# A change to a kernel

A Trainium2 kernel in Tile. Each change is traced through the code before it is run; then its result is given, and at the end why.

## The inputs

From the reference program:

~~~python
D_MODEL = 2048
BATCH = 1
SEQ = 256
DEPTH = 1
HEAD_DIM = 128
N_ATTN_HEADS = 8
ATTN_WIDTH = N_ATTN_HEADS * HEAD_DIM
N_CONV_GROUPS = 8
CONV_CH = N_CONV_GROUPS * HEAD_DIM
MIX_WIDTH = ATTN_WIDTH + CONV_CH
IN_COLS = 3 * ATTN_WIDTH + 2 * CONV_CH
CONV_K = 31
MOBA_BLOCK = 256
MOBA_TOPK = 3
Q_CHUNK = 128
D_FF = -(-8 * D_MODEL // (3 * 256)) * 256
N_MOD = 6
RMS_EPS = 1e-6
LN_EPS = 1e-5
NEG_INF = -1e30
CHUNK = 64
N_META = 16
D_ATTN = D_MODEL // 2
ATTN_HEADS = D_ATTN // HEAD_DIM
POOL_WINDOWS = (2, 4, 8, 16)
N_POOL_GROUPS = len(POOL_WINDOWS)
D_POOL = D_MODEL // 2
POOL_GROUP_DIM = D_POOL // N_POOL_GROUPS
D_FF_2 = 11 * D_MODEL // 4
CONV_WIDTH = 3
Q_BLOCK = 128
EPS = 1e-6
SPLIT_SIZES = (D_ATTN, D_ATTN, D_ATTN, ATTN_HEADS, D_POOL, D_MODEL, D_MODEL)
SPLIT_IDX = tuple(int(i) for i in np.cumsum(SPLIT_SIZES)[:-1])
D_IN = sum(SPLIT_SIZES)
F_OFF = 3 * D_ATTN
_drawn_inputs = setup_inputs
def setup_inputs(seed=0):
    out = dict(first_inputs(seed))
    for name, value in second_inputs(seed + 1).items():
        if name != "x":
            out[name + "_2"] = value
    return out
def setup_inputs(seed=0):
    import zlib
    import numpy as np
    out = dict(_drawn_inputs(seed))
    spreads = {}
    factors = {'mix_pre_g': 7.378,
     'mix_post_g': 7.185,
     'conv_b': 4.908,
     'conv_ln_g': 7.377,
     'conv_ln_b': 8.0,
     'ffn_pre_g': 5.957,
     'ffn_post_g': 7.903,
     'mix_pre_g_2': 3.217,
     'mix_post_g_2': 11.642,
     'ffn_pre_g_2': 9.057,
     'ffn_conv_b_2': 21.383,
     'ffn_post_g_2': 65.15}
    for name, (base, spread) in spreads.items():
        noise = np.random.default_rng([zlib.crc32(name.encode()), seed]).standard_normal(out[name].shape)
        drawn = base * np.exp(spread * noise) if base else spread * noise
        out[name] = __import__('jax').numpy.asarray(drawn.astype(out[name].dtype))
    for name, factor in factors.items():
        out[name] = (out[name] * factor).astype(out[name].dtype)
    return out
~~~

## The kernel

This version passes the check below. Parts that the changes do not touch are left out, as marked.

~~~python
from contextlib import ExitStack
import concourse.bass as bass
import concourse.tile as tile
from concourse import mybir
from concourse._compat import with_exitstack
F32 = mybir.dt.float32
FR = mybir.dt.float32r
BF = mybir.dt.bfloat16
AF = mybir.ActivationFunctionType
ALU = mybir.AluOpType
AX = mybir.AxisListType
D = 2048
KT = D // 128
S = 256
H = 8
HD = 128
CK = 31
DFF = 5632
FT = DFF // 128
NM = 16
L2 = NM + S
SCALE = HD ** -0.5
RMS_EPS = 1e-6
LN_EPS = 1e-5
NEG = -1e30
KO1 = 6
KO2 = 6
QKB = 3.6
WOB = 2.9
THIRDS = ((0, 4), (4, 8), (8, 11))
def _columns(spec):
    off, at = 0, {}
    for name, n in spec:
        at[name] = slice(off, off + n)
        off += n
    return at, off
C1, NC1 = _columns((
    ("ident", 128), ("ada_b", 96), ("mix_pre", 16), ("mix_post", 16),
))
C2, NC2 = _columns((
    ("mask", L2), ("conv_w", 8 * CK), ("conv_b", 8), ("ln_g", 8), ("ln_b", 8),
    ("ffn_pre", 16), ("ffn_post", 16),
    ("mix_pre_2", 16), ("mix_post_2", 16), ("ffn_pre_2", 16),
    ("bq", 8), ("bk", 8), ("bv", 8), ("bu", 8), ("bga", 16), ("bgp", 16), ("bf", 1),
    ("pool_scale", 8), ("conv_w_2", 3 * 88), ("conv_b_2", 88), ("meta_last", 32), ("meta_mask", NM),
))
@with_exitstack
def tile_two_blocks(ctx: ExitStack, tc: tile.TileContext, x, c, col1, col2, meta_t, ada, w_in_ko, w_in_t,
                    w_v, w_out_1, ffn_ko_1, ffn_half_1, ffn_up_1, ffn_dn_1, w_in_ko_2, w_f_2, w_in_t_2, pool_w_2,
                    w_gates_2, w_po_2, w_out_2, post_rows_2, ffn_ko_2, ffn_up_2, ffn_dn_2, out):
    nc = tc.nc
    cst = ctx.enter_context(tc.tile_pool(name="cst", bufs=1))
    slab = ctx.enter_context(tc.tile_pool(name="slab", bufs=1))
    wp = ctx.enter_context(tc.tile_pool(name="wp", bufs=4))
    tp = ctx.enter_context(tc.tile_pool(name="tp", bufs=4))
    sp = ctx.enter_context(tc.tile_pool(name="sp", bufs=4))
    ps = ctx.enter_context(tc.tile_pool(name="ps", bufs=1, space=bass.MemoryType.PSUM))
    V, A, PE = nc.vector, nc.scalar, nc.tensor
    def acc():
        return ps.tile([128, 512], F32, name="acc", tag="acc", bufs=6)
    def small_ps():
        return ps.tile([128, 512], F32, name="sps", tag="sps", bufs=2)
    def tmp():
        return tp.tile([128, 512], F32, name="tmp", tag="tmp")
    def col(n=2):
        return sp.tile([128, n], F32, name=f"col{n}", tag=f"col{n}")
    def take(tag):
        return slab.tile([128, 4352], F32, name=tag, tag=tag)
    def view(t, k, n, off=0):
        return t[:, off:off + k * n].rearrange("p (k n) -> p k n", n=n)
    def raw(src, n):
        t = wp.tile([128, 2048], F32, name="raw", tag="raw")
        nc.sync.dma_start(t[:, :n], src)
        return t
    def split(src, n):
        hi = wp.tile([128, 1024], FR, name="whi", tag="whi", bufs=3)
        lo = wp.tile([128, 1024], FR, name="wlo", tag="wlo", bufs=3)
        A.copy(hi[:, :n], src)
        V.tensor_sub(lo[:, :n], src, hi[:, :n].bitcast(F32))
        return hi, lo
    def split_act(hi, lo, src):
        A.copy(hi.bitcast(FR), src)
        V.tensor_sub(lo.bitcast(FR), src, hi)
    def mm3(o, wh, wl, xh, xl, start, stop):
        PE.matmul(o, lhsT=wh, rhs=xh, start=start, stop=False)
        PE.matmul(o, lhsT=wh, rhs=xl, start=False, stop=False)
        PE.matmul(o, lhsT=wl, rhs=xh, start=False, stop=stop)
    bgq, debt = [], [0.0]
    def later(cost, f):
        bgq.append((cost, f))
    def bg(us):
        debt[0] = min(debt[0] + us, us) if not bgq else debt[0] + us
        while bgq and debt[0] > 0:
            cost, f = bgq.pop(0)
            debt[0] -= cost
            f()
    def bg_all():
        while bgq:
            bgq.pop(0)[1]()
        debt[0] = 0.0
    def gemm_t(o, src, xh, xl, k0=0, nk=16):
        r = raw(src, nk * 128)
        for h in range(0, nk, 8):
            hi, lo = split(r[:, h * 128:(h + 8) * 128], 1024)
            for i in range(8):
                k = k0 + h + i
                s = slice(i * 128, i * 128 + 128)
                mm3(o, hi[:, s], lo[:, s], xh(k), xl(k), h + i == 0, h + i == nk - 1)
    def gemm_t32(o, src, x):
        r = raw(src, 2048)
        for k in range(KT):
            PE.matmul(o, lhsT=r[:, k * 128:k * 128 + 128], rhs=x[:, k], start=k == 0, stop=k == KT - 1)
    def gemm_n(o0, o1, src, xh, xl, ks, start, stop):
        r = raw(src, 2048)
        for h in range(2):
            hi, lo = split(r[:, h * 1024:(h + 1) * 1024], 1024)
            for i in range(2):
                k = ks[2 * h + i]
                s = slice(i * 512, i * 512 + 512)
                st = start and h + i == 0
                sp_ = stop and h == 1 and i == 1
                for t, o in ((0, o0), (1, o1)):
                    q = slice(t * 128, t * 128 + 128)
                    PE.matmul(o, lhsT=xh(k)[:, q], rhs=hi[:, s], start=st, stop=False)
                    PE.matmul(o, lhsT=xh(k)[:, q], rhs=lo[:, s], start=False, stop=False)
                    PE.matmul(o, lhsT=xl(k)[:, q], rhs=hi[:, s], start=False, stop=sp_)
    k1 = cst.tile([128, NC1], F32, name="k1")
    k2 = cst.tile([128, NC2], F32, name="k2")
    X = cst.tile([128, 2, D], F32, name="X")
    cb = cst.tile([128, D], F32, name="cb")
    ones = cst.tile([128, 128], F32, name="ones")
    mean_c = cst.tile([128, 128], F32, name="mean_c")
    mhalf = cst.tile([128, 16], F32, name="mhalf")
    junk_v = cst.tile([128, 512], BF, name="junk_v")
    junk_a = cst.tile([128, 512], BF, name="junk_a")
    hm = cst.tile([128, KT, NM], F32, name="hm")
    crow = wp.tile([128, 2048], F32, name="raw", tag="raw")
    nc.sync.dma_start(crow[0:1], c)
    nc.sync.dma_start(k1, col1)
    for t in range(2):
        for h in range(2):
            nc.sync.dma_start(X[:, t, h * 1024:(h + 1) * 1024], x[t, :, h * 1024:(h + 1) * 1024])
    V.memset(ones, 1.0)
# ... lines 144 to 146 left out
    def kc(name):
        return k1[:, C1[name]] if name in C1 else k2[:, C2[name]]
    ada_b = kc("ada_b").rearrange("p (m k) -> p m k", k=16)
    def rsqrt(o, ss, n, eps):
        m = col(16)
        w = ss.shape[1]
        V.tensor_scalar(m[:, :w], ss, 1.0 / n, eps, op0=ALU.mult, op1=ALU.add)
        nc.gpsimd.tensor_tensor(o, m[:, :w], mhalf[:, :w], op=ALU.pow)
    def diag(rs):
        d = tp.tile([128, 2, 128], F32, name="diag", tag="diag", bufs=2)
        for t in range(2):
            V.tensor_scalar(d[:, t], ident, rs[:, t:t + 1], None, op0=ALU.mult)
        return d
    def sumsq_x(ss):
        for t in range(2):
            for q in range(4):
                A.activation(junk_a, X[:, t, q * 512:(q + 1) * 512], AF.Square, accum_out=ss[:, t, q:q + 1])
    def rstd_of(ss, n=D):
        s2, rs = col(2), col(2)
        V.tensor_reduce(s2, ss, axis=AX.X, op=ALU.add)
        rsqrt(rs, s2, n, RMS_EPS)
        return rs
    def ss_tile():
        return sp.tile([128, 2, 4], F32, name="ss4", tag="ss4")
    def norm_t(d, k):
        p = small_ps()
        for t in range(2):
            PE.matmul(p[:, t * 128:t * 128 + 128], lhsT=X[:, t, k * 128:k * 128 + 128], rhs=d[:, t],
                      start=True, stop=True)
        return p[:, :256]
    def ada_acc(m, k, o):
        r = raw(ada[m, k], 2048)
        for q in range(4):
            s = slice(q * 512, q * 512 + 512)
            V.scalar_tensor_tensor(junk_v, r[:, s], 1.0, cb[:, s], op0=ALU.mult, op1=ALU.mult,
                                   accum_out=o[:, q:q + 1])
    def scale_shift(msc, msh, gname, k, s):
        a = sp.tile([128, 2, 4], F32, name="ada4", tag="ada4")
        def end():
            ada_acc(msh, k, a[:, 1])
            r = col(2)
            V.tensor_reduce(r, a, axis=AX.X, op=ALU.add)
            V.tensor_add(s[:, 1:2], r[:, 1:2], ada_b[:, msh, k:k + 1])
            V.tensor_add(r[:, 0:1], r[:, 0:1], ada_b[:, msc, k:k + 1])
            V.scalar_tensor_tensor(s[:, 0:1], r[:, 0:1], 1.0, kc(gname)[:, k:k + 1], op0=ALU.add, op1=ALU.mult)
        return (lambda: ada_acc(msc, k, a[:, 0])), end
    def scsh():
        return sp.tile([128, 2], F32, name="scsh", tag="scsh", bufs=18)
    def gain_rows(G, m, post):
        ga = sp.tile([128, KT, 4], F32, name="gacc", tag="gacc", bufs=1)
        gc = sp.tile([128, KT], F32, name="gcol", tag="gcol", bufs=1)
        def one(k):
            ada_acc(m, k, ga[:, k])
        def chunk(q):
            s = slice(4 * q, 4 * q + 4)
            V.tensor_reduce(gc[:, s], ga[:, s], axis=AX.X, op=ALU.add)
            V.tensor_add(gc[:, s], gc[:, s], ada_b[:, m, s])
            V.tensor_mul(gc[:, s], gc[:, s], kc(post)[:, s])
            rows_from(G, gc, q)
        for q in range(4):
            for k in range(4 * q, 4 * q + 4):
                later(2.5, lambda k=k: one(k))
            later(1.2, lambda q=q: chunk(q))
    def rows_from(G, gc, q):
        d4 = tmp()
        for i in range(4):
            V.tensor_scalar(d4[:, i * 128:i * 128 + 128], ident, gc[:, 4 * q + i:4 * q + i + 1], None, op0=ALU.mult)
        p = small_ps()
        PE.matmul(p, lhsT=ones, rhs=d4, start=True, stop=True)
        A.copy(G[:, q * 512:(q + 1) * 512], p)
    def residual(yg, ssy):
        rs = rstd_of(ssy)
        ssx = ss_tile()
        for t in range(2):
            for q in range(4):
                s = slice(q * 512, q * 512 + 512)
                V.scalar_tensor_tensor(X[:, t, s], yg[:, t, s], rs[:, t:t + 1], X[:, t, s],
                                       op0=ALU.mult, op1=ALU.add)
                A.activation(junk_a, X[:, t, s], AF.Square, accum_out=ssx[:, t, q:q + 1])
        return ssx
    ssx = ss_tile()
    sumsq_x(ssx)
    for q in range(4):
        p = small_ps()
        PE.matmul(p, lhsT=ones[0:1, :], rhs=crow[0:1, q * 512:(q + 1) * 512], start=True, stop=True)
        A.activation(cb[:, q * 512:(q + 1) * 512], p, AF.Silu)
    dg = diag(rstd_of(ssx))
    HA, HB = take("HA"), take("HB")
    hh, hl = view(HA, KT, 256), view(HB, KT, 256)
    Cb = take("C")
    h32 = view(Cb, KT, 256)
    Bb = take("B")
    upad = view(Bb, 8, 286)
    V.memset(upad[:, :, 0:30], 0.0)
    Ab = take("A")
    cy = view(Ab, 8, 256)
    vt = view(Ab, 2, 1024, 2048)
    def hhf(k):
        return hh[:, k].bitcast(FR)
    def hlf(k):
        return hl[:, k].bitcast(FR)
    def h_tile(k, s, dgt):
        p = norm_t(dgt, k)
        V.tensor_scalar(h32[:, k], p, s[:, 0:1], s[:, 1:2], op0=ALU.mult, op1=ALU.add)
        split_act(hh[:, k], hl[:, k], h32[:, k])
    def glu(i, p):
        sg = tmp()
        A.activation(sg[:, :256], p[:, 256:], AF.Sigmoid)
        V.tensor_mul(upad[:, i, 30:], sg[:, :256], p[:, :256])
    cw = kc("conv_w").rearrange("p (i k) -> p i k", k=CK)
    def conv_taps(i, t0, t1):
        for t in range(t0, t1):
            u = upad[:, i, t:t + 256]
            if t == 0:
                V.tensor_scalar(cy[:, i], u, cw[:, i, 0:1], kc("conv_b")[:, i:i + 1], op0=ALU.mult, op1=ALU.add)
            else:
                V.scalar_tensor_tensor(cy[:, i], u, cw[:, i, t:t + 1], cy[:, i], op0=ALU.mult, op1=ALU.add)
    def conv_queue(i):
        for t0 in range(0, CK, 8):
            later(3.1, lambda t0=t0: conv_taps(i, t0, min(CK, t0 + 8)))
    accs = [acc() for _ in range(KO1)]
    for k in range(KT):
        s = scsh()
        for f in scale_shift(1, 0, "mix_pre", k, s):
            f()
        if k == 0:
            nc.sync.dma_start(k2, col2)
        h_tile(k, s, dg)
        w = raw(w_in_ko[k], 12 * 128)
        for i in range(KO1):
            for g in range(2):
                o = (2 * i + g) * 128
                PE.matmul(accs[i][:, g * 256:g * 256 + 256], lhsT=w[:, o:o + 128], rhs=h32[:, k],
                          start=k == 0 and g == 0, stop=k == KT - 1 and g == 1)
    for i in range(KO1):
        glu(i, accs[i])
        conv_queue(i)
    for i in range(KO1, 8):
        p = acc()
        for g in range(2):
            gemm_t32(p[:, g * 256:g * 256 + 256], w_in_t[2 * (i - KO1) + g], h32)
            bg(6.0)
        glu(i, p)
        conv_queue(i)
    for n in range(2):
        o = [acc(), acc()]
        for kq in range(4):
            w = raw(w_v[n, kq], 2048)
            for i in range(4):
                k = 4 * kq + i
                for t in range(2):
                    PE.matmul(o[t], lhsT=h32[:, k, t * 128:t * 128 + 128], rhs=w[:, i * 512:i * 512 + 512],
                              start=k == 0, stop=k == KT - 1)
            bg(6.5)
        for t in range(2):
            A.copy(vt[:, t, n * 512:n * 512 + 512], o[t])
    mh, ml = {}, {}
    def mix_slabs():
        mh[0], ml[0] = view(take("C"), KT, 256), view(take("D"), KT, 256)
    def ln_mean():
        p = small_ps()
        for i in range(8):
            PE.matmul(p[:, :256], lhsT=mean_c, rhs=cy[:, i], start=i == 0, stop=i == 7)
        for i in range(8):
            V.tensor_sub(cy[:, i], cy[:, i], p[:, :256])
    def ln_rest():
        p = small_ps()
        for i in range(8):
            sq = tmp()
            A.activation(sq[:, :256], cy[:, i], AF.Square)
            for t in range(2):
                PE.matmul(p[:, t:t + 1], lhsT=sq[:, t * 128:t * 128 + 128], rhs=ones[:, 0:1],
                          start=i == 0 and t == 0, stop=i == 7 and t == 1)
        rs = col(2)
        rsqrt(rs, p[:, 0:2], 1024, LN_EPS)
        d = diag(rs)
        pb = small_ps()
        PE.matmul(pb[:, :256], lhsT=ones, rhs=d, start=True, stop=True)
        rb = tmp()
        A.copy(rb[:, :256], pb[:, :256])
        for i in range(8):
            t = tmp()
            V.tensor_mul(t[:, :256], cy[:, i], rb[:, :256])
            A.activation(t[:, 256:], t[:, :256], AF.Silu, scale=kc("ln_g")[:, i:i + 1], bias=kc("ln_b")[:, i:i + 1])
            split_act(mh[0][:, 8 + i], ml[0][:, 8 + i], t[:, 256:])
    mix_slabs()
    later(3.0, ln_mean)
    later(6.0, ln_rest)
    sc2 = [scsh() for _ in range(KT)]
    have = []
    def sc2_queue(k):
        a, b = scale_shift(4, 3, "ffn_pre", k, sc2[k])
        later(2.6, a)
        later(2.6, b)
        later(0.0, lambda: have.append(k))
    for k in range(8):
        sc2_queue(k)
    mask = kc("mask")
    m1 = mask[:, 16:272]
    def softmax(s_ap, o_ap, msk, cq=None):
        n = s_ap.shape[0]
        if cq is None:
            V.scalar_tensor_tensor(o_ap, s_ap, SCALE, msk, op0=ALU.mult, op1=ALU.add)
        else:
            V.scalar_tensor_tensor(o_ap, s_ap, cq, msk, op0=ALU.add, op1=ALU.add)
        prob(o_ap, n)
    def prob(o_ap, n):
        mx, sm = col(1), col(1)
        mx, sm = mx[:n], sm[:n]
        V.tensor_reduce(mx, o_ap, axis=AX.X, op=ALU.max, negate=True)
        A.activation(o_ap, o_ap, AF.Exp, bias=mx, accum_out=sm)
        V.reciprocal(sm, sm)
        A.activation(o_ap, o_ap, AF.Copy, scale=sm)
    def attn_head(h, qt, kt):
        p = small_ps()
        PE.matmul(p[:, 0:128], lhsT=qt[:, 0:128], rhs=kt[:, 0:128], start=True, stop=True)
        PE.matmul(p[:, 128:384], lhsT=qt[:, 128:256], rhs=kt, start=True, stop=True)
        s = tmp()
        softmax(p[:, 0:128], s[:, 0:128], m1[:, 128:256])
        softmax(p[:, 128:384], s[:, 128:384], m1)
        pt = small_ps()
        for i in range(3):
            PE.transpose(pt[:, i * 128:i * 128 + 128], s[:, i * 128:i * 128 + 128], ident)
        pts = tmp()
        A.copy(pts[:, :384], pt[:, :384])
        po = small_ps()
        hs = slice(h * 128, h * 128 + 128)
        PE.matmul(po[:, 0:256], lhsT=vt[:, 0, hs], rhs=pts[:, 0:256], start=True, stop=False)
        PE.matmul(po[:, 128:256], lhsT=vt[:, 1, hs], rhs=pts[:, 256:384], start=False, stop=True)
        split_act(mh[0][:, h], ml[0][:, h], po[:, :256])
    qk = view(Bb, 8, 256, 8 * 286)
    for h in range(H):
        p = acc()
        j = 2 * (8 - KO1) + 2 * h
        for g in range(2):
            gemm_t(p[:, g * 256:g * 256 + 256], w_in_t[j + g], hhf, hlf)
            bg(QKB)
        qt, kt = qk[:, 2 * (h % 4)], qk[:, 2 * (h % 4) + 1]
        A.copy(qt, p[:, :256])
        A.copy(kt, p[:, 256:])
        attn_head(h, qt, kt)
    while len(bgq) > 24:
        bgq.pop(0)[1]()
    left, bgq[:] = bgq[:], []
    y = view(take("A"), 2, D)
    G = take("B")
    gain_rows(G, 2, "mix_post")
    bgq += left
    ssy = ss_tile()
    def mhf(k):
        return mh[0][:, k].bitcast(FR)
    def mlf(k):
        return ml[0][:, k].bitcast(FR)
    def y_out(y, G, o, t, n, ssy):
        s = slice(n * 512, n * 512 + 512)
        A.activation(junk_a, o, AF.Square, accum_out=ssy[:, t, n:n + 1])
        V.tensor_mul(y[:, t, s], o, G[:, s])
    for n in range(4):
        o = [acc(), acc()]
        order = (0, 2, 3, 1)
        for i, kq in enumerate(order):
            gemm_n(o[0], o[1], w_out_1[n, kq], mhf, mlf, range(4 * kq, 4 * kq + 4), i == 0, i == 3)
            bg(WOB)
        for t in range(2):
            y_out(y, G, o[t], t, n, ssy)
    def down(src, ah, al, y, k0, k1, base, first, last, G, ssy, us=0.0):
        for n in range(4):
            o = [acc(), acc()]
            for kq in range(k0, k1):
                gemm_n(o[0], o[1], src[n, kq], ah, al, range(4 * kq - base, 4 * kq - base + 4), kq == k0, kq == k1 - 1)
                bg(us)
            s = slice(n * 512, n * 512 + 512)
            for t in range(2):
                if first:
                    A.copy(y[:, t, s], o[t])
                elif not last:
                    V.tensor_add(y[:, t, s], y[:, t, s], o[t])
                else:
                    V.tensor_add(y[:, t, s], y[:, t, s], o[t])
                    A.activation(junk_a, y[:, t, s], AF.Square, accum_out=ssy[:, t, n:n + 1])
                    V.tensor_mul(y[:, t, s], y[:, t, s], G[:, s])
    dg = diag(rstd_of(residual(y, ssy)))
    HA, HB = take("HA"), take("HB")
    hh, hl = view(HA, KT, 256), view(HB, KT, 256)
    def ffn_h1(k):
        while k not in have:
            bgq.pop(0)[1]()
        p = norm_t(dg, k)
        t = tmp()
        V.tensor_scalar(t[:, :256], p, sc2[k][:, 0:1], sc2[k][:, 1:2], op0=ALU.mult, op1=ALU.add)
        split_act(hh[:, k], hl[:, k], t[:, :256])
    act = {}
    def actf(w):
        return lambda k: act[w][:, k].bitcast(FR)
    def swiglu(j, p, q=None):
        t = tmp()
        if q is not None:
            u = tmp()
            V.tensor_add(u, p, q)
            p = u
        A.activation(t[:, :256], p[:, :256], AF.Silu)
        V.tensor_mul(t[:, 256:], t[:, :256], p[:, 256:])
        split_act(act["h"][:, j], act["l"][:, j], t[:, 256:])
    def ahead(prod, ks, body, n=2):
        ks = list(ks)
        for k in ks[:n]:
            prod(k)
        for i, k in enumerate(ks):
            if i + n < len(ks):
                prod(ks[i + n])
            body(k)
    for k in range(8, KT):
        sc2_queue(k)
    part = [view(take(t), 8, 512) for t in ("A", "B")]
    act["h"], act["l"] = view(take("C"), 16, 256), view(take("D"), 16, 256)
    for half in range(2):
        ks = range(8 * half, 8 * half + 8)
        accs = [acc() for _ in range(KO1)]
        def body(k):
            r = raw(ffn_ko_1[k], 12 * 128)
            for h in range(2):
                hi, lo = split(r[:, h * 768:(h + 1) * 768], 768)
                for i in range(6):
                    g = i % 2
                    mm3(accs[3 * h + i // 2][:, g * 256:g * 256 + 256], hi[:, i * 128:i * 128 + 128],
                        lo[:, i * 128:i * 128 + 128], hhf(k), hlf(k), k == ks[0] and g == 0, k == ks[-1] and g == 1)
            if half == 0:
                bg(1.0)
        ahead(ffn_h1, ks, body)
        for j in range(16):
            if j < KO1:
                p = accs[j]
            else:
                p = acc()
                r = raw(ffn_half_1[half, j - KO1], 2048)
                for g in range(2):
                    hi, lo = split(r[:, g * 1024:(g + 1) * 1024], 1024)
                    for i, k in enumerate(ks):
                        mm3(p[:, g * 256:g * 256 + 256], hi[:, i * 128:i * 128 + 128], lo[:, i * 128:i * 128 + 128],
                            hhf(k), hlf(k), i == 0, i == 7)
                if half == 0:
                    bg(2.6)
            q = part[j // 8][:, j % 8]
            if half == 0:
                A.copy(q, p)
            else:
                swiglu(j, p, q)
    y = view(take("A"), 2, D)
    G = take("B")
    gain_rows(G, 5, "ffn_post")
    def meta():
        mt = tmp()
        nc.sync.dma_start(mt[:, :256], meta_t)
        sq = tmp()
        A.activation(sq[:, :256], mt[:, :256], AF.Square)
        p = small_ps()
# ... lines 503 to 506 left out
        for k in range(KT):
            V.scalar_tensor_tensor(hm[:, k], mt[:, k * 16:k * 16 + 16], kc("mix_pre_2")[:, k:k + 1], rs,
                                   op0=ALU.mult, op1=ALU.mult)
    later(8.0, meta)
    ssy = ss_tile()
    for ti, (k0, k1_) in enumerate(THIRDS):
        if ti:
            act["h"], act["l"] = view(take("C"), 16, 256), view(take("D"), 16, 256)
            for j in range(4 * k0, 4 * k1_):
                p = acc()
                for g in range(2):
                    gemm_t(p[:, g * 256:g * 256 + 256], ffn_up_1[j - 16, g], hhf, hlf)
                    bg(2.0)
                swiglu(j - 4 * k0, p)
        down(ffn_dn_1, actf("h"), actf("l"), y, k0, k1_, 4 * k0, ti == 0, ti == 2, G, ssy, 2.0)
    bg_all()
    dg = diag(rstd_of(residual(y, ssy)))
    HA, HB = take("HA"), take("HB")
    hh, hl = view(HA, KT, L2), view(HB, KT, L2)
# ... lines 526 to 528 left out
    def norm_split(k, p, g, hk, lk):
        A.activation(hk.bitcast(FR), p, AF.Copy, scale=g)
        V.scalar_tensor_tensor(lk.bitcast(FR), p, g, hk, op0=ALU.mult, op1=ALU.subtract)
    def from14(k):
        return hh[:, k, 14:].bitcast(FR)
    def from14l(k):
        return hl[:, k, 14:].bitcast(FR)
# ... lines 536 to 543 left out
    accs = [acc() for _ in range(KO2)]
    def body(k):
        r = raw(w_in_ko_2[k], 768)
        hi, lo = split(r[:, :768], 768)
        for i in range(KO2):
            mm3(accs[i][:, :L2], hi[:, i * 128:i * 128 + 128], lo[:, i * 128:i * 128 + 128], hhf(k), hlf(k),
                k == 0, k == KT - 1)
    ahead(lambda k: norm_split(k, norm_t(dg, k), gp2[:, k:k + 1], hh[:, k, 16:], hl[:, k, 16:]), range(KT), body)
    def u_out(i, p):
        A.activation(up2[(i // 2) % 2][:, i % 2, 16:], p[:, :L2], AF.Identity, bias=kc("bu")[:, i:i + 1])
# ... lines 554 to 571 left out
    rw = raw(pool_w_2, 2048)
    def pool_mm(g, hi, lo):
        dh, dl = dsplit[g % 2]
        for n in range(2):
            p = acc()
            for k in range(2):
                o = ((g % 2) * 2 + k) * 256 + n * 128
                mm3(p[:, :258], hi[:, o:o + 128], lo[:, o:o + 128], dh[:, k].bitcast(FR), dl[:, k].bitcast(FR),
                    k == 0, k == 1)
            i = 2 * g + n
            norm_split(i, p[:, :258], kc("pool_scale")[:, i:i + 1], plh[:, i], pll[:, i])
    fb = view(take("B"), 2, 528)[0:8]
    ncT = sp.tile([8, L2], F32, name="ncT", tag="ncT", bufs=1)
    nck = sp.tile([128, 2, 8], F32, name="nck", tag="nck", bufs=1)
# ... lines 586 to 622 left out
    Bb = take("B")
    vk = view(Bb, 2, 1024)
    vm = Bb[0:16, 2048:3072]
    def v_out(h, p):
        t = tmp()
        A.activation(t[:, :L2], p[:, :L2], AF.Identity, bias=kc("bv")[:, h:h + 1])
        q = small_ps()
        for i in range(2):
            PE.transpose(q[:, i * 128:i * 128 + 128], t[:, 16 + 128 * i:144 + 128 * i], ident)
        PE.transpose(q[0:16, 256:384], t[:, 0:16], ident)
        hs = slice(h * 128, h * 128 + 128)
        A.copy(vk[:, :, hs], q[:, 0:256].rearrange("p (t d) -> p t d", d=128))
        A.copy(vm[:, hs], q[0:16, 256:384])
# ... lines 636 to 645 left out
    bqs = sp.tile([128, 8], F32, name="bqs", tag="bqs", bufs=1)
# ... lines 647 to 671 left out
        hs = slice(h * 128, h * 128 + 128)
# ... lines 673 to 676 left out
    def attn_meta():
# ... lines 678 to 680 left out
        cd = sp.tile([8, 8, 2], F32, name="cd", tag="cd", bufs=1)
# ... lines 682 to 713 left out
    def plane(t):
        return lambda k: t[:, k].bitcast(FR)
# ... lines 716 to 718 left out
        ga = tmp()
# ... lines 720 to 733 left out
    G = take("HA")
    nc.sync.dma_start(G[:, :D], bass.AP(tensor=post_rows_2.tensor, offset=post_rows_2.offset, ap=[[0, 128], [1, D]]))
    y = view(take("D"), 2, D)
    ym = sp.tile([128, KT, 2], F32, name="ym", tag="ym", bufs=1)
# ... lines 738 to 752 left out
    def col_rms(src):
        sq = sp.tile([128, 2, KT], F32, name="sq2", tag="sq2", bufs=1)
        s2 = col(2)
        V.tensor_mul(sq, src.rearrange("p k t -> p t k"), src.rearrange("p k t -> p t k"))
        V.tensor_reduce(s2, sq, axis=AX.X, op=ALU.add)
        p = small_ps()
        PE.matmul(p[:, 0:2], lhsT=ones, rhs=s2, start=True, stop=True)
        rs = col(2)
        rsqrt(rs, p[:, 0:2], D, RMS_EPS)
        return rs.rearrange("p (o t) -> p o t", o=1).to_broadcast([128, KT, 2])
    def gcol(name):
        return kc(name).rearrange("p (k o) -> p k o", o=1).to_broadcast([128, KT, 2])
# ... lines 765 to 771 left out
    dg = diag(rstd_of(residual(y, ssy)))
    HA, HB = take("HA"), take("HB")
    hh, hl = view(HA, KT, 258), view(HB, KT, 258)
    split_act(hh[:, :, 0:2], hl[:, :, 0:2], ym)
    fp2 = kc("ffn_pre_2")
    cw2 = kc("conv_w_2").rearrange("p (j k) -> p j k", k=3)
    def conv3(o, p, j):
        A.activation(o, p[:, 0:256], AF.Identity, scale=cw2[:, j, 0:1], bias=kc("conv_b_2")[:, j:j + 1])
        V.scalar_tensor_tensor(o, p[:, 1:257], cw2[:, j, 1:2], o, op0=ALU.mult, op1=ALU.add)
        V.scalar_tensor_tensor(o, p[:, 2:258], cw2[:, j, 2:3], o, op0=ALU.mult, op1=ALU.add)
    def geglu(j, slot, pg, pv):
        t = tmp()
        conv3(t[:, :256], pg, j)
        A.activation(t[:, :256], t[:, :256], AF.Gelu_apprx_tanh)
        conv3(t[:, 256:], pv, FT + j)
        V.tensor_mul(t[:, 256:], t[:, 256:], t[:, :256])
        split_act(act["h"][:, slot], act["l"][:, slot], t[:, 256:])
    accs = [acc() for _ in range(KO2)]
    def body(k):
        r = raw(ffn_ko_2[k], 768)
        hi, lo = split(r[:, :768], 768)
        for i in range(KO2):
            mm3(accs[i][:, :258], hi[:, i * 128:i * 128 + 128], lo[:, i * 128:i * 128 + 128], hhf(k), hlf(k),
                k == 0, k == KT - 1)
    ahead(lambda k: norm_split(k, norm_t(dg, k), fp2[:, k:k + 1], hh[:, k, 2:], hl[:, k, 2:]), range(KT), body)
    y = view(take("C"), 2, D)
    G = take("D")
    nc.sync.dma_start(G[:, :D], bass.AP(tensor=post_rows_2.tensor, offset=post_rows_2.offset + D, ap=[[0, 128], [1, D]]))
    ssy = ss_tile()
    for ti, (k0, k1_) in enumerate(THIRDS):
        act["h"], act["l"] = view(take("A"), 16, 256), view(take("B"), 16, 256)
        for j in range(4 * k0, 4 * k1_):
            if j < KO2 // 2:
                pg, pv = accs[2 * j], accs[2 * j + 1]
            else:
                pg, pv = acc(), acc()
                gemm_t(pg[:, :258], ffn_up_2[j - KO2 // 2, 0], hhf, hlf)
                gemm_t(pv[:, :258], ffn_up_2[j - KO2 // 2, 1], hhf, hlf)
            geglu(j, j - 4 * k0, pg, pv)
        down(ffn_dn_2, actf("h"), actf("l"), y, k0, k1_, 4 * k0, ti == 0, ti == 2, G, ssy)
    rs = rstd_of(ssy)
    for t in range(2):
        for q in range(2):
            s = slice(q * 1024, q * 1024 + 1024)
            V.scalar_tensor_tensor(X[:, t, s], y[:, t, s], rs[:, t:t + 1], X[:, t, s], op0=ALU.mult, op1=ALU.add)
            nc.sync.dma_start(out[t, :, s], X[:, t, s])
def _stationary(w):
    k, n = w.shape
    return w.reshape(k // 128, 128, n // 128, 128).transpose(2, 1, 0, 3)
def _moving(w):
    k, n = w.shape
    return w.reshape(k // 512, 4, 128, n // 512, 512).transpose(3, 0, 2, 1, 4)
def _cols(v):
    return v.reshape(-1, 128).T
def _layout(a):
    import numpy as np
    def z(*shape):
        return np.zeros(shape, np.float32)
    o = {}
    o["x"] = a["x"].reshape(2, 128, D)
    o["c"] = a["c"].reshape(1, D)
    mask = np.where(np.arange(L2)[None, :] - 144 <= np.arange(128)[:, None], 0.0, NEG).astype(np.float32)
    b2 = a["b_in_2"][0]
    mm = z(128, NM)
# ... lines 836 to 838 left out
    vals = {
        "ident": np.eye(128, dtype=np.float32), "ada_b": _cols(a["ada_b"][0]),
        "mix_pre": _cols(a["mix_pre_g"][0]), "mix_post": _cols(a["mix_post_g"][0]),
        "mask": mask,
        "conv_w": a["conv_w"][0].reshape(CK, 8, 128).transpose(2, 1, 0).reshape(128, -1),
        "conv_b": _cols(a["conv_b"][0]), "ln_g": _cols(a["conv_ln_g"][0]), "ln_b": _cols(a["conv_ln_b"][0]),
        "ffn_pre": _cols(a["ffn_pre_g"][0]), "ffn_post": _cols(a["ffn_post_g"][0]),
# ... lines 846 to 849 left out
        "pool_scale": _cols(a["pool_scale_2"][0]),
        "conv_w_2": a["ffn_conv_w_2"][0].reshape(3, 88, 128).transpose(2, 1, 0).reshape(128, -1),
        "conv_b_2": _cols(a["ffn_conv_b_2"][0]),
        "meta_mask": mm,
        "meta_last": a["meta_tokens_2"][14:16].reshape(2, KT, 128).transpose(2, 1, 0).reshape(128, -1),
    }
    o["col1"] = np.concatenate([vals[n] for n in C1], axis=1)
    o["col2"] = np.concatenate([vals[n] for n in C2], axis=1)
    o["meta_t"] = a["meta_tokens_2"].reshape(NM, KT, 128).transpose(2, 1, 0).reshape(128, -1)
    o["ada"] = a["ada_w"][0].reshape(D, 6, KT, 128).transpose(1, 2, 3, 0)
    w = _stationary(a["w_in"][0])
    wq, wk, wa, wg = w[0:8], w[8:16], w[24:32], w[32:40]
    ag = np.stack([wa, wg], axis=1)
    o["w_in_ko"] = ag[:KO1].transpose(3, 2, 0, 1, 4).reshape(KT, 128, -1)
    qk = np.stack([wq, wk], axis=1)
    o["w_in_t"] = np.concatenate([ag[KO1:].reshape(-1, 128, D), qk.reshape(-1, 128, D)])
    o["w_v"] = _moving(a["w_in"][0][:, 2048:3072]).reshape(2, 4, 128, 2048)
    o["w_out_1"] = _moving(a["w_out"][0]).reshape(4, 4, 128, 2048)
    gu = np.stack([_stationary(a["w_gate"][0]), _stationary(a["w_up"][0])], axis=1)
    o["ffn_ko_1"] = gu[:KO1].transpose(3, 2, 0, 1, 4).reshape(KT, 128, -1)
    o["ffn_half_1"] = gu[KO1:16].reshape(16 - KO1, 2, 128, 2, 8, 128).transpose(3, 0, 2, 1, 4, 5).reshape(2, 16 - KO1, 128, 2048)
    o["ffn_up_1"] = gu[16:].reshape(FT - 16, 2, 128, 2048)
    o["ffn_dn_1"] = _moving(a["w_down"][0]).reshape(4, 11, 128, 2048)
    w2 = a["w_in_2"][0]
    u = _stationary(w2[:, 3080:4104])
    o["w_in_ko_2"] = u[:KO2].transpose(2, 1, 0, 3).reshape(KT, 128, -1)
    f = z(D, 128)
    f[:, :H] = w2[:, 3072:3080]
    o["w_f_2"] = _stationary(f).reshape(128, 2048)
    q, k, v = (_stationary(w2[:, i * 1024:(i + 1) * 1024]).reshape(8, 128, 2048) for i in range(3))
    o["w_in_t_2"] = np.concatenate([u[KO2:].reshape(-1, 128, 2048), v, np.stack([q, k], axis=1).reshape(16, 128, 2048)])
    o["pool_w_2"] = a["pool_w_2"][0].reshape(4, 2, 128, 256).transpose(2, 0, 1, 3).reshape(128, 2048)
    ga, gp = (_stationary(w2[:, i:i + D]).reshape(KT, 128, 2048) for i in (4104, 6152))
    o["w_gates_2"] = np.stack([ga, gp], axis=1)
    ao, po = (_stationary(a[n][0]).reshape(KT, 128, 1024) for n in ("w_attn_o_2", "w_pool_o_2"))
    o["w_po_2"] = np.concatenate([po, ao], axis=2)
    o["w_out_2"] = _stationary(a["w_out_2"][0]).reshape(KT, 128, 2048)
    o["post_rows_2"] = np.stack([a["mix_post_g_2"][0], a["ffn_post_g_2"][0]])
    up = _stationary(a["w_ffn_up_2"][0])
    gv = np.stack([up[:FT], up[FT:]], axis=1)
    o["ffn_ko_2"] = gv[:KO2 // 2].transpose(3, 2, 0, 1, 4).reshape(KT, 128, -1)
    o["ffn_up_2"] = gv[KO2 // 2:].reshape(FT - KO2 // 2, 2, 128, 2048)
    o["ffn_dn_2"] = _moving(a["w_ffn_down_2"][0]).reshape(4, 11, 128, 2048)
    return o
_INS = ["x", "c", "col1", "col2", "meta_t", "ada", "w_in_ko", "w_in_t", "w_v", "w_out_1", "ffn_ko_1", "ffn_half_1", "ffn_up_1",
        "ffn_dn_1", "w_in_ko_2", "w_f_2", "w_in_t_2", "pool_w_2", "w_gates_2", "w_po_2", "w_out_2", "post_rows_2",
        "ffn_ko_2", "ffn_up_2", "ffn_dn_2"]
_OUTS = [((2, 128, D), "float32")]
def kernel(**inputs):
    import numpy as _np
    import concourse.bacc as _bacc
    import concourse.tile as _tile
    from concourse import mybir as _mybir
    from concourse.bass_utils import run_bass_kernel_spmd as _run
# ... lines 904 to 906 left out
    for name in _INS:
        a = _np.ascontiguousarray(laid[name])
        arrays[f"in_{name}_dram"] = a
        args.append(nc.dram_tensor(f"in_{name}_dram", a.shape, _mybir.dt.from_np(a.dtype), kind="ExternalInput").ap())
    for i, (shape, dtype) in enumerate(_OUTS):
        dt = _mybir.dt.from_np(_np.dtype(dtype))
        args.append(nc.dram_tensor(f"out_{i}_dram", shape, dt, kind="ExternalOutput").ap())
    with _tile.TileContext(nc) as tc:
        tile_two_blocks(tc, *args)
    r = _run(nc, [arrays], core_ids=[0])
    return r.results[0]["out_0_dram"].reshape(1, S, D)
~~~

## The check

Each version is built for the chip and then run in the instruction-level simulator with its race detector on. The run must end, and the outputs must be finite and agree with the reference within bounds. A version can fail by a data race, a semaphore race, a deadlock, NaN or inf, wrong values, a read of memory that it has not written, or a refusal by the build. The simulator fills memory that was never written with NaN and refuses most reads of bytes that still belong to an earlier tile. Tile gives a tile its slot at its first write; tiles of one tag take their slots in the order in which the code first writes them, while other ready work may be reordered; a deadlock over slots is found when the kernel is built. The race detector takes semaphore waits and drains, with what follows from them, as order. Queue order serves between TensorE's matmuls and transposes, except in the row-tile case below; on another engine it does not order a compute instruction's write after an earlier compute instruction's read, whatever the distance. It also counts as data races, when nothing orders them, two engines on one PSUM bank and 32-partition quadrant, reads included; two matmuls from different row tiles of one tiling mode into one bank and quadrant; and two Pool instructions in which different Q7 cores both read or both write the same 16 partitions, the cores being counted from each operand's start partition. A wait on an engine's compute instruction covers its earlier compute instructions. Most reads of SBUF or PSUM bytes last written under another tensor's name are refused, padding included.

## Change 1, to the kernel above

~~~diff
--- before.py
+++ after.py
@@ -25,7 +25,8 @@
 NEG = -1e30
 KO1 = 6
 KO2 = 6
-QKB = 3.6
+S1B = 3.0
+QKB = 5.5
 WOB = 2.9
 THIRDS = ((0, 4), (4, 8), (8, 11))
 def _columns(spec):
@@ -45,7 +46,7 @@
     ("pool_scale", 8), ("conv_w_2", 3 * 88), ("conv_b_2", 88), ("meta_last", 32), ("meta_mask", NM),
 ))
 @with_exitstack
-def tile_two_blocks(ctx: ExitStack, tc: tile.TileContext, x, c, col1, col2, meta_t, ada, w_in_ko, w_in_t,
+def tile_two_blocks(ctx: ExitStack, tc: tile.TileContext, x, c, col1, col2, meta_t, ada, w_in_ko, w_in_half,
                     w_v, w_out_1, ffn_ko_1, ffn_half_1, ffn_up_1, ffn_dn_1, w_in_ko_2, w_f_2, w_in_t_2, pool_w_2,
                     w_gates_2, w_po_2, w_out_2, post_rows_2, ffn_ko_2, ffn_up_2, ffn_dn_2, out):
     nc = tc.nc
@@ -131,7 +132,7 @@
     ones = cst.tile([128, 128], F32, name="ones")
     mean_c = cst.tile([128, 128], F32, name="mean_c")
     mhalf = cst.tile([128, 16], F32, name="mhalf")
-    junk_v = cst.tile([128, 512], BF, name="junk_v")
+    junk_v = cst.tile([128, 1024], BF, name="junk_v")
     junk_a = cst.tile([128, 512], BF, name="junk_a")
     hm = cst.tile([128, KT, NM], F32, name="hm")
     crow = wp.tile([128, 2048], F32, name="raw", tag="raw")
@@ -176,12 +177,12 @@
         return p[:, :256]
     def ada_acc(m, k, o):
         r = raw(ada[m, k], 2048)
-        for q in range(4):
-            s = slice(q * 512, q * 512 + 512)
+        for q in range(2):
+            s = slice(q * 1024, q * 1024 + 1024)
             V.scalar_tensor_tensor(junk_v, r[:, s], 1.0, cb[:, s], op0=ALU.mult, op1=ALU.mult,
                                    accum_out=o[:, q:q + 1])
     def scale_shift(msc, msh, gname, k, s):
-        a = sp.tile([128, 2, 4], F32, name="ada4", tag="ada4")
+        a = sp.tile([128, 2, 2], F32, name="ada2", tag="ada2")
         def end():
             ada_acc(msh, k, a[:, 1])
             r = col(2)
@@ -193,7 +194,7 @@
     def scsh():
         return sp.tile([128, 2], F32, name="scsh", tag="scsh", bufs=18)
     def gain_rows(G, m, post):
-        ga = sp.tile([128, KT, 4], F32, name="gacc", tag="gacc", bufs=1)
+        ga = sp.tile([128, KT, 2], F32, name="gacc", tag="gacc", bufs=1)
         gc = sp.tile([128, KT], F32, name="gcol", tag="gcol", bufs=1)
         def one(k):
             ada_acc(m, k, ga[:, k])
@@ -231,16 +232,16 @@
         PE.matmul(p, lhsT=ones[0:1, :], rhs=crow[0:1, q * 512:(q + 1) * 512], start=True, stop=True)
         A.activation(cb[:, q * 512:(q + 1) * 512], p, AF.Silu)
     dg = diag(rstd_of(ssx))
-    HA, HB = take("HA"), take("HB")
-    hh, hl = view(HA, KT, 256), view(HB, KT, 256)
-    Cb = take("C")
-    h32 = view(Cb, KT, 256)
+    h32 = view(take("C"), KT, 256)
+    hs = take("D")
+    hh, hl = view(hs, 8, 256), view(hs, 8, 256, 2048)
     Bb = take("B")
     upad = view(Bb, 8, 286)
     V.memset(upad[:, :, 0:30], 0.0)
     Ab = take("A")
     cy = view(Ab, 8, 256)
     vt = view(Ab, 2, 1024, 2048)
+    p_ag, p_qk = view(take("HA"), 8, 512), view(take("HB"), 8, 512)
     def hhf(k):
         return hh[:, k].bitcast(FR)
     def hlf(k):
@@ -248,11 +249,13 @@
     def h_tile(k, s, dgt):
         p = norm_t(dgt, k)
         V.tensor_scalar(h32[:, k], p, s[:, 0:1], s[:, 1:2], op0=ALU.mult, op1=ALU.add)
-        split_act(hh[:, k], hl[:, k], h32[:, k])
+        if k < 8:
+            split_act(hh[:, k], hl[:, k], h32[:, k])
     def glu(i, p):
-        sg = tmp()
-        A.activation(sg[:, :256], p[:, 256:], AF.Sigmoid)
-        V.tensor_mul(upad[:, i, 30:], sg[:, :256], p[:, :256])
+        t, sg = tmp(), tmp()
+        V.tensor_add(t, p_ag[:, i], p)
+        A.activation(sg[:, :256], t[:, 256:], AF.Sigmoid)
+        V.tensor_mul(upad[:, i, 30:], sg[:, :256], t[:, :256])
     cw = kc("conv_w").rearrange("p (i k) -> p i k", k=CK)
     def conv_taps(i, t0, t1):
         for t in range(t0, t1):
@@ -265,7 +268,7 @@
         for t0 in range(0, CK, 8):
             later(3.1, lambda t0=t0: conv_taps(i, t0, min(CK, t0 + 8)))
     accs = [acc() for _ in range(KO1)]
-    for k in range(KT):
+    for k in range(8):
         s = scsh()
         for f in scale_shift(1, 0, "mix_pre", k, s):
             f()
@@ -277,32 +280,63 @@
             for g in range(2):
                 o = (2 * i + g) * 128
                 PE.matmul(accs[i][:, g * 256:g * 256 + 256], lhsT=w[:, o:o + 128], rhs=h32[:, k],
-                          start=k == 0 and g == 0, stop=k == KT - 1 and g == 1)
+                          start=k == 0 and g == 0, stop=k == 7 and g == 1)
     for i in range(KO1):
-        glu(i, accs[i])
-        conv_queue(i)
-    for i in range(KO1, 8):
+        A.copy(p_ag[:, i], accs[i])
+    def h_later(k):
+        s = scsh()
+        a, b = scale_shift(1, 0, "mix_pre", k, s)
+        later(2.4, a)
+        later(2.4, b)
+        later(0.8, lambda: h_tile(k, s, dg))
+    for k in range(8, KT):
+        h_later(k)
+    for j in range(10):
         p = acc()
+        r = raw(w_in_half[j], 2048)
         for g in range(2):
-            gemm_t32(p[:, g * 256:g * 256 + 256], w_in_t[2 * (i - KO1) + g], h32)
-            bg(6.0)
+            hi, lo = split(r[:, g * 1024:(g + 1) * 1024], 1024)
+            for k in range(8):
+                mm3(p[:, g * 256:g * 256 + 256], hi[:, k * 128:k * 128 + 128], lo[:, k * 128:k * 128 + 128],
+                    hhf(k), hlf(k), k == 0, k == 7)
+        A.copy(p_ag[:, KO1 + j] if j < 8 - KO1 else p_qk[:, j - (8 - KO1)], p)
+        bg(S1B)
+    for n in range(2):
+        o = [acc(), acc()]
+        for kq in range(2):
+            gemm_n(o[0], o[1], w_v[n, kq], hhf, hlf, range(4 * kq, 4 * kq + 4), kq == 0, kq == 1)
+            bg(S1B)
+        for t in range(2):
+            A.copy(vt[:, t, n * 512:n * 512 + 512], o[t])
+    bg_all()
+    def half_pair(p, j):
+        r = raw(w_in_half[10 + j], 2048)
+        for g in range(2):
+            for k in range(8):
+                o = (g * 8 + k) * 128
+                PE.matmul(p[:, g * 256:g * 256 + 256], lhsT=r[:, o:o + 128], rhs=h32[:, 8 + k],
+                          start=k == 0, stop=k == 7)
+    for i in range(8):
+        p = acc()
+        half_pair(p, i)
         glu(i, p)
         conv_queue(i)
+        bg(5.5)
+    mh, ml = {}, {}
+    mh[0], ml[0] = view(take("HA"), KT, 256), view(take("D"), KT, 256)
     for n in range(2):
         o = [acc(), acc()]
-        for kq in range(4):
-            w = raw(w_v[n, kq], 2048)
+        for kq in range(2):
+            w = raw(w_v[n, 2 + kq], 2048)
             for i in range(4):
-                k = 4 * kq + i
+                k = 8 + 4 * kq + i
                 for t in range(2):
                     PE.matmul(o[t], lhsT=h32[:, k, t * 128:t * 128 + 128], rhs=w[:, i * 512:i * 512 + 512],
-                              start=k == 0, stop=k == KT - 1)
-            bg(6.5)
+                              start=k == 8, stop=k == KT - 1)
+            bg(5.8)
         for t in range(2):
-            A.copy(vt[:, t, n * 512:n * 512 + 512], o[t])
-    mh, ml = {}, {}
-    def mix_slabs():
-        mh[0], ml[0] = view(take("C"), KT, 256), view(take("D"), KT, 256)
+            s = slice(n * 512, n * 512 + 512)
+            V.tensor_add(vt[:, t, s], vt[:, t, s], o[t])
     def ln_mean():
         p = small_ps()
         for i in range(8):
@@ -329,11 +363,11 @@
             V.tensor_mul(t[:, :256], cy[:, i], rb[:, :256])
             A.activation(t[:, 256:], t[:, :256], AF.Silu, scale=kc("ln_g")[:, i:i + 1], bias=kc("ln_b")[:, i:i + 1])
             split_act(mh[0][:, 8 + i], ml[0][:, 8 + i], t[:, 256:])
-    mix_slabs()
     later(3.0, ln_mean)
     later(6.0, ln_rest)
+    have = []
+    later(0.0, lambda: have.append("ln"))
     sc2 = [scsh() for _ in range(KT)]
-    have = []
     def sc2_queue(k):
         a, b = scale_shift(4, 3, "ffn_pre", k, sc2[k])
         later(2.6, a)
@@ -374,18 +408,16 @@
         PE.matmul(po[:, 0:256], lhsT=vt[:, 0, hs], rhs=pts[:, 0:256], start=True, stop=False)
         PE.matmul(po[:, 128:256], lhsT=vt[:, 1, hs], rhs=pts[:, 256:384], start=False, stop=True)
         split_act(mh[0][:, h], ml[0][:, h], po[:, :256])
-    qk = view(Bb, 8, 256, 8 * 286)
+    qk = view(Bb, 4, 512, 8 * 286)
     for h in range(H):
         p = acc()
-        j = 2 * (8 - KO1) + 2 * h
-        for g in range(2):
-            gemm_t(p[:, g * 256:g * 256 + 256], w_in_t[j + g], hhf, hlf)
-            bg(QKB)
-        qt, kt = qk[:, 2 * (h % 4)], qk[:, 2 * (h % 4) + 1]
-        A.copy(qt, p[:, :256])
-        A.copy(kt, p[:, 256:])
+        half_pair(p, 8 + h)
+        t = qk[:, h % 4]
+        V.tensor_add(t, p_qk[:, h], p)
+        qt, kt = t[:, :256], t[:, 256:]
+        bg(QKB)
         attn_head(h, qt, kt)
-    while len(bgq) > 24:
+    while "ln" not in have:
         bgq.pop(0)[1]()
     left, bgq[:] = bgq[:], []
     y = view(take("A"), 2, D)
@@ -860,9 +892,10 @@
     w = _stationary(a["w_in"][0])
     wq, wk, wa, wg = w[0:8], w[8:16], w[24:32], w[32:40]
     ag = np.stack([wa, wg], axis=1)
-    o["w_in_ko"] = ag[:KO1].transpose(3, 2, 0, 1, 4).reshape(KT, 128, -1)
+    o["w_in_ko"] = ag[:KO1].transpose(3, 2, 0, 1, 4).reshape(KT, 128, -1)[:8]
     qk = np.stack([wq, wk], axis=1)
-    o["w_in_t"] = np.concatenate([ag[KO1:].reshape(-1, 128, D), qk.reshape(-1, 128, D)])
+    pr = np.concatenate([ag, qk]).reshape(16, 2, 128, 2, 8, 128).transpose(3, 0, 2, 1, 4, 5).reshape(2, 16, 128, 2048)
+    o["w_in_half"] = np.concatenate([pr[0, KO1:], pr[1]])
     o["w_v"] = _moving(a["w_in"][0][:, 2048:3072]).reshape(2, 4, 128, 2048)
     o["w_out_1"] = _moving(a["w_out"][0]).reshape(4, 4, 128, 2048)
     gu = np.stack([_stationary(a["w_gate"][0]), _stationary(a["w_up"][0])], axis=1)
@@ -891,7 +924,7 @@
     o["ffn_up_2"] = gv[KO2 // 2:].reshape(FT - KO2 // 2, 2, 128, 2048)
     o["ffn_dn_2"] = _moving(a["w_ffn_down_2"][0]).reshape(4, 11, 128, 2048)
     return o
-_INS = ["x", "c", "col1", "col2", "meta_t", "ada", "w_in_ko", "w_in_t", "w_v", "w_out_1", "ffn_ko_1", "ffn_half_1", "ffn_up_1",
+_INS = ["x", "c", "col1", "col2", "meta_t", "ada", "w_in_ko", "w_in_half", "w_v", "w_out_1", "ffn_ko_1", "ffn_half_1", "ffn_up_1",
         "ffn_dn_1", "w_in_ko_2", "w_f_2", "w_in_t_2", "pool_w_2", "w_gates_2", "w_po_2", "w_out_2", "post_rows_2",
         "ffn_ko_2", "ffn_up_2", "ffn_dn_2"]
 _OUTS = [((2, 128, D), "float32")]
~~~

### Trace

1. Hunks in order.
- Constants `S1B`, `QKB`: pacing of `bg` only.
- Signature, `_INS`: `w_in_t` becomes `w_in_half`.
- `junk_v` [128,1024] bf16; `ada_acc` two chunks of 1024; `ada2` [128,2,2]; `gacc` [128,16,2].
- Slabs: `h32` in C; `hh`/`hl` (8 k-tiles each) in D; `p_ag` in HA; `p_qk` in HB.
- `h_tile` splits only k<8; `glu` adds `p_ag[:, i]`, with two `tmp`.
- First loop k=0..7, tag `acc`; copies into `p_ag`; `h_later` queues k=8..15 (tag `scsh`); loop over `w_in_half[0..9]`; `gemm_n` for v; `bg_all`; `half_pair`.
- `mh` in HA, `ml` in D; second v half added into `vt`.
- `have` gains "ln"; `qk` viewed [4,512]; the drain loop ends on "ln".
- `_layout`: `w_in_ko[:8]`, `w_in_half`.

2. Layout. `_stationary` gives [ntile,128,16,128]. `concatenate([ag, qk])` is [16,2,128,16,128]. The reshape gives (pair,g,p,half,k,m), the transpose (half,pair,p,g,k,m), so column = (g*8+k)*128, which equals `o` in `half_pair`. `w_in_half` has 10+16=26 entries. j=0,1 are ag pairs 6,7 into `p_ag[:,6]`, `p_ag[:,7]`; j=2..9 are qk heads 0..7 into `p_qk[:,0..7]`. `half_pair(p,i)` reads 10+i (ag pair i, upper half); `half_pair(p,8+h)` reads 18..25 (head h, q then k). In `gemm_n`, slice h*1024+i*512 is k=`ks[2h+i]`, 0..7 over kq=0,1, inside the 8 tiles of `hh`; `w_v[n,2+kq]` covers k=8..15. Indices agree.

3. `ada_acc`. `r[:, 0:1024]`, `r[:, 1024:2048]` against the same `cb` slices; output `junk_v` has 1024 columns. Both accumulator columns of `a[:,0]`, `a[:,1]` and `ga[:,k]` are written before `tensor_reduce`. Both SBUF inputs start at partition 0. Nothing unwritten is summed.

4. PSUM flags. The Trainium skill, page "PSUM — Partial Sum Buffer", states that a first matmul clears the written-bits, not the data, of its whole bank on the 32-partition quadrants it writes. First loop: `start` only at k=0,g=0; g=1 finds clear bits and overwrites; the stop moved to k=7. In the j loop and `half_pair`, g=0 finishes all eight k before g=1 starts, so the cleared bits of columns 0..255 are never accumulated onto again. The second v half starts at k=8 once per `o[t]`, each its own bank. Sums are right: lower half from SBUF plus upper half from PSUM. Each `tensor_add` has one PSUM input.

5. Writes before reads. `h32[:,8..15]` is written by the queued `h_tile`; its first reader `half_pair` follows `bg_all()`. `p_ag[0..5]` comes from `accs`, 6..7 from j=0,1, all before `glu`. `vt` is copied in the first half, then added to. `dg` (tag `diag`, bufs 2) lives until `bg_all`; the next `diag` is in `ln_rest`, later. Conv work is queued before `ln_mean`, first in first out.

6. Slab slots (bufs 1). Can a first write wait on a later reader?
- HA: `p_ag` last read by `glu(7)`; `mh` first written in `ln_rest` or `attn_head(0)`, both later.
- D: `hs` last read by the first-half `gemm_n`; `ml` written later.
- HB: `p_qk` last read at head 7; next HB write in `ffn_h1`.
- HA again: `mh` is read by the `w_out_1` loop; `ffn_h1` writes `hh` after it.
- C: `h32` last read at head 7; next C write in `swiglu`.
- B: `G` first written in `chunk(0)`, after head 7 reads `qk`; the "ln" loop has already traced every `upad` read.
- A: `y` follows `ln_rest` by the same loop.
No cycle. `qk` spans 2288..4336 of 4352 columns.

7. `scsh`, 18 slots. k=0..7 are each read by their `h_tile` at once; k=8..15 are written in `end` and read by the next queued item. Then at most 16 `sc2` tiles are live: 16 of 18. `ada2` with 4 slots holds one open tile at a time. `acc`: six freed by the copies before j=0 writes. `raw` inside `bg` is taken after the current `r` is fully split or read.

8. Queue order around `gain_rows`. Does `y_out(n)` read `G` chunk n after it is traced? Each chunk costs 4×2.5+1.2=11.2; four `bg(2.9)` give 11.6 per n. The "ln" loop pops without touching `debt`. An item pops when the cost before it is below the total credit plus the starting debt. `chunk(0)` has 10.0 before it and needs start debt > −1.6; `chunk(1)` 21.2<23.2+d; later ones are looser. So the starting debt matters.

9. Debt by hand. `bg_all` sets 0. glu loop, 12.4 queued per trip, `bg(5.5)`: 44 credit, 15 items pop (46.5), d=−2.5. v loop: 23.2 more, 67.2 total; 22 items (68.2), d=−1.0. Left: 10 conv items (31.0), `ln_mean` 3, `ln_rest` 6, the marker, then 16 items of 2.6 with markers. Heads give 8×5.5=44; credit net 43. Conv takes 31, `ln_mean` pops at 31 (→34), `ln_rest` at 34 (→40). Per head the net credit is 4.5, 10, 15.5, 21, 26.5, 32, 37.5, 43. Head 5: costs reach 31<32, `ln_mean` pops, 34. Head 6: 34<37.5, `ln_rest` pops, 40. Head 7: marker pops, a(0) to 42.6, 42.6<43 so b(0) to 45.2. d=−2.2.

10. `w_out_1`, n=0, d=−2.2. The queue is not empty, so debt adds.
- bg 1: 0.7, `one(0)` pops, −1.8.
- bg 2: 1.1, `one(1)`, −1.4.
- bg 3: 1.5, `one(2)`, −1.0.
- bg 4: 1.9, `one(3)`, −0.6; the loop stops.
`chunk(0)` has not popped. `y_out(y, G, o[0], 0, 0, ssy)` then traces `V.tensor_mul(y[:, t, s], o, G[:, s])` on `G[:, 0:512]`, before `A.copy(G[:, q*512:...], p)` in `rows_from`. The new B tile has no write at all yet. The exact zero cases were checked: 46.5 and 68.2 are not ties, and 0.4 at head 7 is clear of rounding. Recheck of glu loop: 4(i+1) items have been queued by trip i, pops never empty the queue; at trip 0 `conv_queue` precedes `bg`, so the plain sum applies.

11. Later n. n=1: `chunk(1)` needs 21.2<23.2−2.2=21.0, false, so `G[:,512:1024]` is also read early. n=2: 32.4<32.6 holds. n=3: 43.6<44.2 holds.

12. Consequence. The read names tile `G` while the B bytes were last written under the earlier tile (`upad` covers columns 0..2287, memset and `glu`). Tile gives the slot at the first write, and the read has no earlier writer to wait on; the write in `chunk(0)` is ordered after it. If the build accepts a read of a tile with no slot, the simulator meets bytes of an earlier tile and refuses. How the builder treats such a read is not shown; the Trainium skill does not say. A slot cycle is not evident, since the earlier B tile's readers all precede.

13. Space: `junk_v` grows 1 KiB, `gacc` shrinks by 128 bytes; D was already a tag. The total cannot be formed with lines left out. `A.copy` and `tensor_add` neighbours are tracked tiles, so Tile adds their waits. Lines left out do not touch this section.

14. Forecast. The arithmetic and slots hold. The pacing leaves debt −2.2 against a limit of −1.6, fixed at trace time on every schedule, so `G[:,0:512]` is read before it is written. The expected failure is a refused read of unwritten or foreign bytes; a build refusal ranks second.

Verdict before the run: it reads memory that it has not written, or goes out of bounds (chance of passing: 5 in 100).

### Result

The version read memory that it had not written, or went out of bounds.

~~~text
RuntimeError: Attempt to read data for sbuf tensor B_2340 (id: 320) accessed memory that's potentially conflicting with
  - B_125 (line 69, id: 24)
~~~

## Trying a fix

Steps 10 to 12 found it: B_2340 is the `G` that `y_out` reads, B_125 the first B tile, and line 69 likely `take`. The `w_out_1` loop must trace chunk n before reading it; an explicit condition there holds whatever debt earlier pacing leaves.

~~~diff
--- before.py
+++ after.py
@@ -205,4 +205,5 @@
             V.tensor_mul(gc[:, s], gc[:, s], kc(post)[:, s])
             rows_from(G, gc, q)
+            have.append((m, q))
         for q in range(4):
             for k in range(4 * q, 4 * q + 4):
@@ -440,4 +441,6 @@
             gemm_n(o[0], o[1], w_out_1[n, kq], mhf, mlf, range(4 * kq, 4 * kq + 4), i == 0, i == 3)
             bg(WOB)
+        while (2, n) not in have:
+            bgq.pop(0)[1]()
         for t in range(2):
             y_out(y, G, o[t], t, n, ssy)
~~~

Each `y_out` for n now follows the `rows_from` that writes its 512 columns, so Tile sees a writer to wait on. No tile is added. The forced chunk uses tags `tmp` and `sps`, not `acc`, and B's earlier readers are already traced, so no slot cycle appears. The second `gain_rows` has ample credit before the last third. What remains is a later fault in `mh` or `ml` reuse, or a race that the stop hid. Chance of passing: 87 in 100.

The patched version passed the check.

By the printed guard every `y_out` of this loop now follows its chunk's writer, and the passing run agrees with that; the patched version was not run on a chip. It cures the fault and keeps the change's halves. The guard forces `chunk(0)` alone, uncharged, and by recount `bg` then reaches the other three in time. It gives up only that chunk's pacing. In `down`, `G[:, s]` still rests on `bg` credit and could take the same guard.

## Why change 1 failed

The deciding rule comes from the code: in `bg` an item pops only while `debt[0] > 0`, and `later` puts no other order between a queued write and the code that reads it. In the earlier kernel the debt entering the `w_out_1` loop was −0.6 (133.6 granted, 134.2 popped), which protected these same lines.

A chip would be harmed too: the code issues the read before its writer, so `y` is scaled by stale bytes.

The trace in hindsight. Steps 8 to 10 decided it: the limit of −1.6, the debt of −2.5, −1.0 and −2.2 at the three stages, and `chunk(0)` still queued at −0.6 all recount correctly, as does step 11 (21.2 against 21.0).

The first result settles the doubt of step 12: the build accepted the read of the unwritten `G`, no slot cycle arose, and the simulator refused the read. It also settles the space total left open in step 13, since the build passed. Step 13's remark that the left-out lines do not touch this section is too wide: `diag`, `rows_from` and `attn_head` use `ident`, which no printed line sets.

The second early read, at n=1, is closed in the patched version as well: `chunk(0)` popped without a charge leaves 1.2 more credit than step 11 counted, and the guard stands behind it.

To carry over. When a change alters the items or costs in a queue of deferred work, or the credit that drains it, recount the carried debt up to each reader of a tile that the queue writes. Confirm that the writer is traced before that reader, unless a line forces it.
